# A change to a kernel

A Trainium2 kernel in Tile. Each change is traced through the code before it is run; then its result is given, and at the end why.

## The inputs

From the reference program:

~~~python
D_MODEL = 1024
BATCH = 1
SEQ = 512
DEPTH = 2
GRID_W = 64
CTX_LEN = 256
ATTN_BLOCK = 128
ROPE_BASE = 10000.0
RMS_EPS = 1e-6
DIFF_HEADS = 4
DIFF_HEAD_DIM = 64
NA_HEADS = 8
NA_HEAD_DIM = 64
NA_WIN_ROWS_MAX = 8
NA_WIN_COLS = 16
MLA_HEADS = 8
MLA_Q_RANK = 256
MLA_KV_RANK = 128
MLA_NOPE_DIM = 64
MLA_ROPE_DIM = 32
MLA_V_DIM = 64
RET_HEADS = 4
RET_QK_DIM = 64
RET_V_DIM = 128
RET_CHUNK = 128
N_EXPERTS = 16
EC_CAPACITY_FACTOR = 2
EXPERT_FF = 1024
DIFF_WIDTH = DIFF_HEADS * 2 * DIFF_HEAD_DIM
NA_WIDTH = NA_HEADS * NA_HEAD_DIM
EVEN_IN = 3 * DIFF_WIDTH + 3 * NA_WIDTH
EVEN_OUT = DIFF_WIDTH + NA_WIDTH
MLA_QK_DIM = MLA_NOPE_DIM + MLA_ROPE_DIM
MLA_WIDTH = MLA_HEADS * MLA_V_DIM
RET_QK_WIDTH = RET_HEADS * RET_QK_DIM
RET_V_WIDTH = RET_HEADS * RET_V_DIM
ODD_IN = MLA_Q_RANK + MLA_KV_RANK + MLA_ROPE_DIM + 2 * RET_QK_WIDTH + 2 * RET_V_WIDTH
ODD_OUT = MLA_WIDTH + RET_V_WIDTH
N_EVEN = (DEPTH + 1) // 2
N_ODD = DEPTH // 2
~~~

The reference program's inputs, by name, type and shape:

~~~text
x: float32 [1, 512, 1024]
c: float32 [1, 1024]
ctx: float32 [1, 256, 1024]
c_ctx: float32 [1024]
ada_w: float32 [2, 1024, 6144]
ada_b: float32 [2, 6144]
norm_mix: float32 [2, 1024]
norm_ffn: float32 [2, 1024]
final_norm: float32 [1024]
even_w_in: float32 [1, 1024, 3072]
even_w_out: float32 [1, 1024, 1024]
diff_lambda: float32 [1, 4, 64]
diff_subln: float32 [1, 128]
na_rpb: float32 [1, 8, 15, 31]
odd_w_in: float32 [1, 1024, 1952]
odd_w_out: float32 [1, 1024, 1024]
mla_q_norm: float32 [1, 256]
mla_w_uq: float32 [1, 256, 768]
mla_kv_norm: float32 [1, 128]
mla_w_ukv: float32 [1, 128, 1024]
ret_decay_logit: float32 [1, 2, 4]
moe_router: float32 [2, 1024, 16]
moe_w1: float32 [2, 16, 1024, 1024]
moe_w3: float32 [2, 16, 1024, 1024]
moe_w2: float32 [2, 16, 1024, 1024]
~~~

## The kernel

This version passes the check below. Parts that the changes do not touch are left out, as marked.

~~~python
import math
from collections import deque
from contextlib import ExitStack
from itertools import islice
import numpy as np
import concourse.bass as bass
import concourse.tile as tile
from concourse import mybir
F32 = mybir.dt.float32
F32R = mybir.dt.float32r
U32 = mybir.dt.uint32
I32 = mybir.dt.int32
AF = mybir.ActivationFunctionType
OP = mybir.AluOpType
AX = mybir.AxisListType
# ... lines 16 to 20 left out
NE = 16
EPS = 1e-6
# ... lines 23 to 28 left out
NA_LAG = 2
# ... lines 30 to 33 left out
def _host_constants():
    f = np.float32
    c = {}
    c["ident"] = np.eye(128, dtype=f)
# ... lines 38 to 51 left out
    for kind, (c0, b) in enumerate(((0, 0), (16, 8), (48, 32))):
        cq = c0 + np.arange(128) // 8
        ck = b + np.arange(256) // 8
        st = np.clip(cq - 8, 0, 48)
        ok = (ck[None] >= st[:, None]) & (ck[None] < st[:, None] + 16)
        m[:, kind] = np.where(ok, 0.0, -1e30)
    c["namask"] = m
# ... lines 59 to 78 left out
def _host_arrays(inp):
# ... lines 80 to 110 left out
    a["moe_w1"] = g["moe_w1"]
    a["moe_w3"] = g["moe_w3"]
    a["moe_w2"] = g["moe_w2"]
    a.update(_host_constants())
# ... lines 115 to 121 stand in the diff
    with ExitStack() as root:
        perm = root.enter_context(tc.tile_pool(name="perm", bufs=1))
        dram = root.enter_context(tc.tile_pool(name="dram", bufs=1, space=DRAM))
        tri = root.enter_context(tc.tile_pool(name="tri", bufs=3, side="right", reuse_waits="tile"))
# ... lines 126 to 129 left out
        ident = perm.tile([P, P], F32, name="ident", tag="ident")
# ... lines 131 to 134 left out
        V.memset(eps, EPS)
# ... lines 136 to 139 left out
        V.tensor_scalar(subln, subln, SUB, None, op0=OP.mult)
# ... lines 141 to 144 left out
        rtile = {}
        def perm_rows(dr, i):
            ap = dr
            return bass.AP(ap.tensor, ap.offset + 16 * i * D, [[D, 16], [64 * D, 8], [1, D]])
# ... lines 149 to 165 stand in the diff
            br = wps[0].tile([P, 512], F32, name="adab", tag="br", bufs=1)
            bsrc = a["ada_b"][0:1, 0:2048]
            for h in range(2):
                S.dma_start(br[64 * h:64 * h + 64, :], bass.AP(bsrc.tensor, bsrc.offset + 512 * h, [[1024, 2], [0, 32], [1, 512]]))
            ps = pp.tile([P, 512], F32, name="ps_ada", tag="pv", bufs=1)
            ws = []
            for n in range(8):
                h, j = n // 4, n % 4
                w = wps[n % 4 // 2].tile([P, 2, 2, 512], F32, name="w_ada", tag="w")
                for kk in range(2):
                    src = a["ada_w"][0, (2 * j + kk) * P:(2 * j + kk + 1) * P, :]
                    ada_ins[7] = Y.dma_start(w[:, kk], bass.AP(src.tensor, src.offset + 512 * h, [[6 * D, P], [1024, 2], [1, 512]]))
                between(n)
                ws.append(w)
                if n >= 4 - 1 and j == 3:
                    hp = slice(64 * h, 64 * h + 64)
                    for k in range(8):
                        for m in range(2):
                            r = 64 * h + 32 * m
                            T.matmul(ps[r:r + 32, :], csil[:, k, :], ws[4 * h + k // 2][:, k % 2, m, :], start=(k == 0), stop=(k == 7))
                    row = sm.tile([P, 512], F32, name="mrow", tag="t2k", bufs=T2K)
                    V.tensor_tensor(row[hp], ps[hp], br[hp], op=OP.add)
                    pt = pp.tile([P, 4, P], F32, name="ps_adat", tag="tr", bufs=1)
                    for c4 in range(4):
                        T.transpose(pt[:, c4, 0:64], row[hp, c4 * P:(c4 + 1) * P], ident[hp, hp])
# ... lines 191 to 193 left out
                    for v in range(2):
                        ada_ins[8] = V.scalar_tensor_tensor(Asc[0][0][:, v, ks], modT[0][:, 1, v, ks], 1.0, norm_t[:, 0, ks], op0=OP.add, op1=OP.mult)
                    yield
        def ada(l, g, csil, wp, pp, sm):
            def load(k):
                w = wp.tile([P, 2048], F32, name="w_ada", tag="w")
                Y.dma_start(w, a["ada_w"][l, k * P:(k + 1) * P, g * 2048:(g + 1) * 2048])
                return w
            br = wp.tile([P, 512], F32, name="adab", tag="br", bufs=1)
            bsrc = a["ada_b"][l:l + 1, g * 2048:(g + 1) * 2048]
            S.dma_start(br, bass.AP(bsrc.tensor, bsrc.offset, [[512, 4], [0, 32], [1, 512]]))
            depth = 2
            ws = deque(load(k) for k in range(depth))
            yield
            ps = pp.tile([P, 512], F32, name="ps_ada", tag="mm")
            for k in range(8):
                w = ws.popleft()
                for j in range(4):
# ... lines 212 to 218 stand in the diff
            yield
            pt = pp.tile([P, 4, P], F32, name="ps_adat", tag="mm")
            for c4 in range(4):
                T.transpose(pt[:, c4, :], row[:, c4 * P:(c4 + 1) * P], ident)
            for c4 in range(4):
                src = pt[:, c4, :].rearrange("p (jh jl q) -> p jh jl q", jh=2, jl=2)[:, :, :, 0:2]
                dst = modT[l][:, 2 * g:2 * g + 2, :, c4::4].rearrange("p m v jl -> p m jl v")
                V.tensor_copy(dst, src)
            for s in range(2):
                if 1 + 3 * s in (2 * g, 2 * g + 1):
                    for v in range(2):
                        V.scalar_tensor_tensor(Asc[l][s][:, v, :], modT[l][:, 1 + 3 * s, v, :], 1.0, norm_t[:, 2 * s + l, :], op0=OP.add, op1=OP.mult)
            if g:
                for half in range(2):
                    j = 2 * (g - 1) + half
                    G.dma_start(garow[l][g - 1, :, half * 512:(half + 1) * 512], row[32 * j:32 * j + 2, :])
        def rstd_pow(dst, ssq, n):
            G.tensor_scalar(dst, ssq, 1.0 / n, EPS, op0=OP.mult, op1=OP.add)
            G.tensor_tensor(dst, dst, mhalf[:, :dst.shape[1]], op=OP.pow)
        def rstd_cols(dst, ssq, n):
            S.activation(dst, ssq, AF.Sqrt, bias=eps[:dst.shape[0]], scale=1.0 / n)
            V.reciprocal(dst, dst)
        def softmax_route(aff, nt, sm):
            mx = sm.tile([P, 4], F32, name="r_mx", tag="r_mx")[:, :nt]
            V.tensor_reduce(mx, aff, op=OP.max, axis=AX.X)
            V.tensor_tensor(aff, aff, mx.unsqueeze(2).to_broadcast([P, nt, 16]), op=OP.subtract)
            S.activation(aff, aff, AF.Exp)
            V.tensor_reduce(mx, aff, op=OP.add, axis=AX.X)
            V.reciprocal(mx, mx)
            V.tensor_tensor(aff, aff, mx.unsqueeze(2).to_broadcast([P, nt, 16]), op=OP.mult)
        def topk(affT, n, cap, vals, idx, sm):
            work = [sm.tile([16, 256], F32, name="tk_w", tag="tk_w")[:, :n] for _ in range(2)]
            iu = sm.tile([16, 64], U32, name="tk_i", tag="tk_i")[:, :cap]
            cur, late = affT, None
            for r in range(cap // 8):
                s = slice(8 * r, 8 * r + 8)
                V.max(vals[:, s], cur)
                if late is not None:
                    V.max_index(*late)
                late = iu[:, s], vals[:, s], cur
# ... lines 259 to 261 left out
            V.max_index(*late)
            V.tensor_copy(idx, iu)
        def load_unit(wp, wu, w_ap, c0, n, c1=None):
            m = n + (0 if c1 is None else 32)
            if n > P:
                u = [wu.tile([P, 8, m], F32R, name="wh", tag="wu") for _ in range(2)]
            else:
                t = wu.tile([P, 2, 8, n], F32R, name="wu", tag="wu")
                u = [t[:, 0], t[:, 1]]
            for c in range(0, m, P):
# ... lines 272 to 274 left out
                Y.dma_start(w, w_ap[:, src:src + b].rearrange("(k p) n -> p k n", p=P))
                split(u[0][:, :, c:c + b], u[1][:, :, c:c + b], w)
            return u
        def split(hi, lo, src):
            S.copy(hi, src)
# ... lines 280 to 292 left out
        def load_wout(name, pool, tag, ws, n):
            for q in range(len(ws), len(ws) + n):
                w = pool.tile([P, 2, D], F32, name="w_out", tag=tag)
                Y.dma_start(w, a[name][q * 256:(q + 1) * 256, :].rearrange("(k p) n -> p k n", p=P))
                ws.append(w)
        def split_wout(ws, order, slots, r):
# ... lines 299 to 302 left out
            for n, q in enumerate(order):
                wh = new("woh")
                for k in range(2):
                    S.copy(wh[:, k, :], ws[q][:, k, :])
                    yield
# ... lines 308 to 312 left out
        def pre0():
# ... lines 314 to 316 left out
            wu = st.enter_context(tc.tile_pool(name="p0u", bufs=4, reuse_waits="tile"))
# ... lines 318 to 331 left out
            with tc.tile_pool(name="p0q", bufs=2, space=PSUM, reuse_waits="tile") as pp, \
                    tc.tile_pool(name="p0o", bufs=1, side="right", reuse_waits="tile") as xo, \
                    tc.tile_pool(name="p0t", bufs=2, side="right", reuse_waits="tile") as sm:
# ... lines 335 to 341 left out
                out_phase(0, lambda i, j: cats[i // 2][:, j, :, i % 2 * P:i % 2 * P + P], parts, sp, xres, rows, xo, sm, pp, lambda: wl.ahead(NW[0][0] + 7, Y))
            return st, wl
        def mix0(st, st_h, wu, stage):
            hx = st_h.enter_context(tc.tile_pool(name="p0h", bufs=1, side="right", reuse_waits="tile"))
            pp = st.enter_context(tc.tile_pool(name="p0p", bufs=2, space=PSUM, reuse_waits="tile"))
            wp = st.enter_context(tc.tile_pool(name="p0w", bufs=2, reuse_waits="tile"))
            lo = st.enter_context(tc.tile_pool(name="p0a", bufs=1, reuse_waits="tile"))
            bp = st.enter_context(tc.tile_pool(name="p0b", bufs=1, reuse_waits="tile"))
            sm = st.enter_context(tc.tile_pool(name="p0s", bufs=2, reuse_waits="tile"))
            st_a = ExitStack()
            aw = st_a.enter_context(tc.tile_pool(name="p0aw", bufs=2, reuse_waits="tile"))
            csil = lo.tile([P, 8, 32], F32, name="csil", tag="csil")
            S.dma_start(csil, a["cp"])
            S.dma_start(ident, a["ident"])
            S.dma_start(norm_t, a["norm_t"])
            S.activation(csil, csil, AF.Silu)
# ... lines 358 to 360 left out
            xb = [wu.tile([P, 2, D], F32, name=f"xb{n}", tag="wu") for n in range(2)]
# ... lines 362 to 365 left out
            for h in range(4):
                if h == 1:
                    jobs += [("v", 1024, 256, "vv", 0), ("v", 1280, 256, "vv", 1)]
                jobs += [("q", 128 * h, P, "d", h), ("k", 512 + 128 * h, P, "d", h)]
            jobs += [("q", 1536, P, "n", 0), ("k", 2048, P, "n", 0), ("v", 2560, 256, "nv", 0), ("v", 2816, 256, "nv", 1)]
            for h in range(1, 4):
                jobs += [("q", 1536 + 128 * h, P, "n", h), ("k", 2048 + 128 * h, P, "n", h)]
            units, qk, cur = {}, {}, [0]
            rope_of = {}
            nvt = {}
            def prep(n):
                if n < len(jobs) and n not in units:
                    units[n] = load_unit(wp, wu, a["even_w_in"], jobs[n][1], jobs[n][2])
            def between(n):
                if n < 3:
                    for i in (2 * n, 2 * n + 1):
                        Y.dma_start(xt[i], perm_rows(a["x"], i) if i < 4 else a["ctx"][(i - 4) * P:(i - 3) * P, :])
                if n == UNIT0:
                    prep(0)
            with tc.tile_pool(name="p0ax", bufs=2, reuse_waits="tile") as ax:
                first = ada_first(csil, [aw, ax], pp, sm, between)
                for g in range(2):
# ... lines 388 to 394 left out
                    for k in range(4 * g, 4 * g + 4):
                        pt = pp.tile([P, 8, P], F32, name="ps_h", tag="S")
                        for i in range(6):
                            T.transpose(pt[:, i, :], xt[i][:, k * P:(k + 1) * P], ident)
                        for v, (n0, n1) in enumerate(((0, 512), (512, 768))):
                            h = sm.tile([P, 512], F32, name="h32", tag="t2k", bufs=T2K)[:, :n1 - n0]
                            A1, B1 = Asc[0][0][:, v, k:k + 1], modT[0][:, 0, v, k:k + 1]
                            act = S.activation(h, pt[:, n0 // P:n1 // P, :].rearrange("p a b -> p (a b)"), AF.Identity, bias=B1, scale=A1)
                            if k == 4 and v == 0:
                                behind = act
                            V.tensor_copy(hh[:, k, n0:n1], h)
                            (V if k % 2 else G).tensor_tensor(hl[:, k, n0:n1], h, hh[:, k, n0:n1].bitcast(F32), op=OP.subtract)
            after = [tc.issue_after(x.ins) for x in (ada_ins[7], ada_ins[8], behind)]
            lam = lo.tile([P, 4, 64], F32, name="lam", tag="lam")
            G.dma_start(lam, a["diff_lambda"].to_broadcast([P, 256]).rearrange("p (a b) -> p a b", a=4))
            nlam = lo.tile([P, 4], F32, name="nlam", tag="nlam")
            V.tensor_tensor(lam[:, 0::2, :], lam[:, 0::2, :], lam[:, 1::2, :], op=OP.mult)
            V.tensor_reduce(nlam[:, 0:2], lam[:, 0::2, :], op=OP.add, axis=AX.X)
            S.activation(nlam[:, 0:2], nlam[:, 0:2], AF.Exp)
            V.tensor_tensor(nlam[:, 2:3], nlam[:, 1:2], nlam[:, 0:1], op=OP.subtract)
            V.tensor_scalar(nlam[:, 3:4], nlam[:, 2:3], -LAM_INIT, None, op0=OP.add)
            def proj_t(wt, dst, scale, rope):
                wh, wl = wt
# ... lines 418 to 424 stand in the diff
                    S.activation(raw, px, AF.Copy, scale=scale)
                    V.stream_shuffle(sh, raw, [(i + 16) % 32 for i in range(32)])
                    G.tensor_tensor(raw, raw, rope[:, 0, :], op=OP.mult)
                    V.tensor_tensor(sh, sh, rope[:, 1, :], op=OP.mult)
                    G.tensor_tensor(raw, raw, sh, op=OP.add)
                    split(dst[:, 0, 0:512], dst[:, 1, 0:512], raw)
                else:
                    split_ps(dst[:, 0, 0:512], dst[:, 1, 0:512], px, scale)
# ... lines 433 to 439 stand in the diff
                wh, wl = wt
                for i in range(6):
                    pv = pp.tile([P, 256], F32, name="ps_pv", tag="mm")
# ... lines 443 to 449 stand in the diff
                    else:
                        V.tensor_copy(dst[:, i, 256 * u:256 * u + 256], pv)
            vv = bp.tile([P, 6, 512], F32, name="vv", tag="big")
            cT = [tri.tile([P, 2, 4, 256], F32, name=f"cT{g}", tag="t") for g in range(3)]
            def job(n):
                kind, _, _, tgt, idx = jobs[n]
# ... lines 456 to 459 left out
                if kind == "v":
                    if tgt == "vv":
                        tgt = vv
                    if tgt == "nv":
                        if idx == 0:
                            nvt["nv"] = bp.tile([P, 6, 512], F32, name="nv", tag="big")
                        tgt = nvt["nv"]
                    yield from proj_v(units.pop(n), tgt, idx)
                else:
                    dst = bp.tile([P, 2, 768], F32R, name="qk_" + kind, tag="qk", bufs=NQK)
                    yield from proj_t(units.pop(n), dst, 0.125 if kind == "q" else 1.0, rope_of["r"] if tgt == "d" else None)
                    qk[kind, tgt, idx] = dst
            def dense(n):
                for _ in range(n):
                    fill.append(job(cur[0]))
                    cur[0] += 1
            with tc.tile_pool(name="p0d", bufs=2, reuse_waits="tile") as dp:
                rope = dp.tile([P, 2, LX], F32, name="rope0", tag="rope0", bufs=1)
                with after[0], after[1], after[2]:
# ... lines 479 to 497 stand in the diff
            namask = np_.tile([P, 3, 256], F32, name="namask", tag="namask", bufs=1)
            G.dma_start(namask, a["namask"])
            nvs = np_.tile([P, 3, 512], F32, name="nvs", tag="nvs", bufs=1)
            for j in range(3):
                G.dma_start(nvs[0:64, j, :], nv[64:128, j, :])
                G.dma_start(nvs[64:128, j, :], nv[0:64, j + 1, :])
            bt = [np_.tile([P, 2, 512], F32, name=f"bt{j}", tag=f"bt{j}", bufs=1) for j in range(2)]
# ... lines 505 to 516 stand in the diff
                        yield
# ... lines 518 to 524 stand in the diff
            return last
        fill = deque()
        fill2 = deque()
        turn = [0]
# ... lines 529 to 536 left out
        def run_fill(n):
            while n > 0:
                turn[0] += 1
                if turn[0] % 3 == 0:
                    step(fill2)
                elif step(fill):
                    n -= 1
                elif not step(fill2):
                    return
                else:
                    n -= 2
        def drain(both=False):
            while fill:
                run_fill(1)
            if both:
                while step(fill2):
                    pass
        def weave(units, n_a, n_b, n_c, lag=1):
            late = deque()
            for u in list(units) + [None] * lag:
                if u is not None:
                    u[0]()
                    run_fill(n_a)
                late.append(u)
                if len(late) > lag:
                    prev = late.popleft()
                    for b in prev[1]:
                        b()
# ... lines 565 to 574 stand in the diff
                k0 = 0 if i < 4 else 512
                n = nk // P
                qs = slice(i * P, (i + 1) * P)
                d = {}
                def A():
                    pr = []
# ... lines 581 to 588 stand in the diff
                        p = dp.tile([P, 768], F32, name="dp", tag="dp", bufs=3)
                        S.activation(p[:, :nk], ps[:, :nk], AF.Exp, bias=st[:, i, c:c + 1], accum_out=st[:, i, 2 + c:3 + c])
                        pr.append(p)
                    V.reciprocal(st[:, i, 4:5], st[:, i, 3:4])
# ... lines 593 to 602 stand in the diff
                        if g0 == 0:
                            V.tensor_copy(d["at"][:, g0:g1, :], pt[:, :g1 - g0, :])
                        else:
# ... lines 606 to 635 stand in the diff
                for _ in late.popleft():
                    pass
        BAND = (0, 64, 192, 256)
        OFF = (16, 8, 8, 0)
        KIND = (0, 1, 1, 2)
        def na_pair(hp, q, kk, nv, nvs, bt, cnt, namask, cT, pp, sm, np_):
            VT = ((nv, 0), (nvs, 0), (nvs, 1), (nv, 2))
            tz = np_.tile([P, 2, 384], F32, name="tz", tag="tz", bufs=1)
            G.dma_start(tz, a["rpb_u"][2 * hp:2 * hp + 2].rearrange("h p n -> p h n"))
            acc_ = {}
            def unit(i):
# ... lines 647 to 649 left out
                def A():
                    st = np_.tile([P, 2, 3], F32, name="nst", tag="nst", bufs=4)
                    ps = pp.tile([P, 2, 512], F32, name="ps_n", tag="S")
                    if i < 4:
                        if i != 2:
                            acc_["b"] = bt[cnt[0] % 2]
                            cnt[0] += 1
                            o8 = OFF[i] * 8
                            G.tensor_tensor(acc_["b"][:, :, 0:256], tz[:, :, o8:o8 + 256], namask[:, KIND[i], :].unsqueeze(1).to_broadcast([P, 2, 256]), op=OP.add)
                        b = acc_["b"]
                    qs = slice(i * P, (i + 1) * P)
                    for n0, k0 in ((0, BAND[i]), (256, 512)) if i < 4 else ((0, 512),):
                        mm3p([(ps[:, e, n0:n0 + 256], q[r, 0, qs], q[r, 1, qs], kk[r, 0, k0:k0 + 256], kk[r, 1, k0:k0 + 256]) for e, r in enumerate(HALF)])
                    if i >= 4:
                        V.tensor_reduce(st[:, :, 0], ps[:, :, 0:256], op=OP.max, axis=AX.X, negate=True)
                    d["sp"] = []
                    for e in range(2):
                        sp = np_.tile([P, 512], F32, name="nsp", tag="nsp", bufs=2 + 2 * NA_LAG)
                        if i < 4:
                            V.tensor_tensor_reduce(sp, ps[:, e, :], b[:, e, :], -1.0, 3e38, OP.add, OP.min, st[:, e, 0:1])
# ... lines 670 to 672 left out
                        d["sp"].append(sp)
                    V.reciprocal(st[:, :, 2], st[:, :, 1])
# ... lines 675 to 677 left out
                def B(e):
                    def f():
                        pt = tr_bank(pp)
                        for c in range(n):
                            T.transpose(pt[:, c, :], d["sp"][e][:, c * P:(c + 1) * P], ident)
# ... lines 683 to 685 left out
                        else:
                            S.copy(nt[:, :n, :], pt[:, :n, :])
                        d["nt"][e] = nt
                    return f
                def C():
# ... lines 691 to 694 left out
                    po, t0 = (acc_["x"], i) if i < 4 else (acc_["c"], i - 4)
                    for c in range(n):
                        for e in range(2):
                            h = 2 * hp + e
                            if i < 4:
                                vt, v0 = VT[i] if c < 2 else (nv, 2)
                            else:
                                vt, v0 = nv, 4
                            T.matmul(po[64 * e:64 * e + 64, t0 * P:(t0 + 1) * P], vt[:, v0 + c, h * 64:h * 64 + 64], d["nt"][e][:, c, :], start=(c == 0), stop=(c == n - 1))
                    if i == 3:
                        for g in range(2):
                            V.tensor_copy(cT[g][:, 1, hp, :], po[:, 256 * g:256 * g + 256])
# ... lines 707 to 713 stand in the diff
                    gidx=perm.tile([96, NE], I32, name="gidx", tag="gidx"),
                    gate=perm.tile([P, NE], F32, name="gate", tag="gate"),
                    gatc=perm.tile([64, NE], F32, name="gatc", tag="gatc"),
                    vals=perm.tile([16, 64], F32, name="tkvc", tag="tkvc"),
# ... lines 718 to 722 left out
        def load_g1(l, v, dst):
            S.dma_start(dst, garow[l][0, v:v + 1, :].to_broadcast([P, D]))
        def load_g2(l):
            if l:
                S.dma_start(rtile[1]["g2"].rearrange("p h n -> p (h n)"), garow[1][1, 0:1, :].to_broadcast([P, D]))
                return
            for v in range(2):
                n = 64 >> v
                for half in range(2):
                    S.dma_start(rtile[0]["g2"][n * half:n * half + n, v, :], garow[0][1, v:v + 1, half * 512:(half + 1) * 512].to_broadcast([n, 512]))
        def out_phase(l, cat, ws, sp, xres, rows, xo, sm, pp, early=None):
# ... lines 734 to 736 left out
            x1, xh, to, xT, xr, cs, ss, ra, cb, y = ({} for _ in range(10))
            def router_parts(v):
                ra[v], t = (xo.tile([P, 8, 16], F32, name=n, tag=f"{n}{v}") for n in ("ra", "rb"))
                cb[v] = xo.tile([P, 2, 16], F32, name="cb", tag=f"cb{v}")
                for dst, src in ((t, modT[l][:, 3, v, :]), (ra[v], Asc[l][1][:, v, :])):
                    G.tensor_tensor(dst, router[:, l], src.unsqueeze(2).to_broadcast([P, 8, 16]), op=OP.mult)
                V.tensor_reduce(cb[v][:, 0, :], t.rearrange("p k e -> p e k"), op=OP.add, axis=AX.X)
# ... lines 744 to 747 left out
            def csplit(i):
                cs[i] = [xo.tile([P, 8, P], F32R, name=n, tag=n, bufs=2) for n in ("ch", "cl")]
                for j in (1, 0) if l else (0, 1):
                    src, js = cat(i, j), slice(4 * j, 4 * j + 4)
                    S.copy(cs[i][0][:, js, :], src)
                    (G if j else V).tensor_tensor(cs[i][1][:, js, :], src, cs[i][0][:, js, :].bitcast(F32), op=OP.subtract)
            def mm(i, half):
# ... lines 755 to 757 left out
                def blocks(py, hs, n0, n1):
                    for n in range(n0, n1):
                        k = order[n]
                        mm3(py, cs[i][0][:, k, :], cs[i][1][:, k, :], ws[k][0][:, hs], ws[k][1][:, hs], n == 0, n == 7)
                if half == 0:
                    x1[i], xh[i], to[i] = rows(i)
                    ss[i] = sm.tile([P, 3], F32, name="ss", tag="ss", bufs=4)
                    y[i] = [pp.tile([P, 512], F32, name="ps_y", tag="mm", bufs=3) for _ in range(2 if i == nt - 1 else 1)]
# ... lines 766 to 772 left out
                elif i < nt - 1:
                    y[i].append(pp.tile([P, 512], F32, name="ps_y", tag="mm", bufs=3))
# ... lines 775 to 778 left out
                if v and not (i == nt - 1 and half):
                    S.copy(x1[i][:, hs], py)
# ... lines 781 to 783 left out
                (V if i == nt - 1 and half else G).tensor_tensor(x1[i][:, hs], x1[i][:, hs], xr[i][:, hs], op=OP.add)
                S.activation(xh[i][:, hs], x1[i][:, hs], AF.Square, accum_out=ss[i][:, half:half + 1])
            def stats(i):
                if to[i][0] is not None:
                    (Y if i == nt - 1 else G).dma_start(to[i][0], x1[i])
                r = ss[i][:, 2:3]
                V.tensor_tensor(r, ss[i][:, 0:1], ss[i][:, 1:2], op=OP.add)
                rstd_cols(r, r, D)
            def normed(i):
# ... lines 793 to 796 left out
                (Y if i == nt - 1 else G).dma_start(to[i][1], xh[i])
            def tr(i, q):
# ... lines 799 to 801 left out
                for c in range(4):
                    k = 4 * q + c
                    T.transpose(pt[:, c, :], x1[i][:, k * P:(k + 1) * P], ident)
                (S.copy if q else V.tensor_copy)(xT[i][:, 4 * q:4 * q + 4, :], pt)
# ... lines 806 to 939 left out
        class Weights:
            def __init__(self, l, ring, drop=0):
                self.l, self.ring, self.pos, self.ready, self.drop = l, deque(ring), 0, {}, drop
# ... lines 943 to 960 left out
        def moe_common(l, st, mw, nv, T):
            wst, wl = mw
            st.enter_context(wst)
            if nv:
                wp2 = st.enter_context(tc.tile_pool(name=f"m{l}v", bufs=nv, reuse_waits="tile"))
# ... lines 966 to 1014 left out
        def moe0(mw, nv):
# ... lines 1016 to 1018 left out
            with ExitStack() as st:
# ... lines 1020 to 1036 left out
                class Down:
                    def __init__(self, e, hT):
                        self.e, self.hT, self.hTc = e, hT, None
# ... lines 1040 to 1131 left out
        def moe1(mw, xacc, iota, nv):
            rt = rtile[1]
            T = Pinned
            with ExitStack() as st:
# ... lines 1136 to 1219 left out
                np_ = NE // 2
# ... lines 1221 to 1246 left out
        def pre1(x2, rs2):
# ... lines 1248 to 1259 left out
            with tc.tile_pool(name="p1q", bufs=2, space=PSUM, reuse_waits="tile") as pp, \
                    tc.tile_pool(name="p1t", bufs=2, side="right", reuse_waits="tile") as sm, \
                    tc.tile_pool(name="p1o", bufs=1, side="right", reuse_waits="tile") as xo:
# ... lines 1263 to 1323 left out
        def project1(st, pp, t, x2, rs2):
            hx = st.enter_context(tc.tile_pool(name="p1h", bufs=1, side="right", reuse_waits="tile"))
            wu = st.enter_context(tc.tile_pool(name="p1u", bufs=4, side="right", reuse_waits="tile"))
            wp = st.enter_context(tc.tile_pool(name="p1w", bufs=2, side="right", reuse_waits="tile"))
# ... lines 1328 to 1331 left out
            units = {}
# ... lines 1333 to 1342 left out
            def transpose(g):
                v = g // 2
                for i in (2 * g, 2 * g + 1):
                    V.tensor_scalar(dg[:, i, :], ident, rs2[:, i, 2:3], None, op0=OP.mult)
                for k2 in range(0, 8, 2):
                    pt = pp.tile([P, 2, 2, P], F32, name="ps_h", tag="mm")
                    for k in (k2, k2 + 1):
                        for i in range(2):
                            T.matmul(pt[:, k - k2, i, :], x2[2 * g + i][:, k * P:(k + 1) * P], dg[:, 2 * g + i, :], start=True, stop=True)
                    for k in (k2, k2 + 1):
                        cols = slice(256 * g, 256 * g + 256)
                        h = sm.tile([P, 256], F32, name="h32", tag="h32", bufs=4)
                        A1, B1 = Asc[1][0][:, v, k:k + 1], modT[1][:, 0, v, k:k + 1]
                        S.activation(h, pt[:, k - k2].rearrange("p a b -> p (a b)"), AF.Identity, bias=B1, scale=A1)
                        V.tensor_copy(hh[:, k, cols], h)
                        (G if k % 2 else V).tensor_tensor(hl[:, k, cols], h, hh[:, k, cols].bitcast(F32), op=OP.subtract)
# ... lines 1359 to 1379 left out
            for n in range(3):
# ... lines 1381 to 1385 left out
                raws.append(sm.tile([P, 768], F32, name="lraw", tag="lraw", bufs=3)[:, :w])
                sqs.append(sm.tile([P, 768], F32, name="lsq", tag="lsq", bufs=3)[:, :w])
# ... lines 1388 to 1425 left out
        def attend1(pp, t, lg, cmT, extra):
            cqT, ckT, krT, uq, ukv, rq1 = (t[n] for n in ("cqT", "ckT", "krT", "uq", "ukv", "rope1"))
            rqT, rkT, rv, rg = (t[n] for n in ("rqT", "rkT", "rv", "rg"))
            with ExitStack() as st:
# ... lines 1430 to 1476 left out
                def retain(h):
# ... lines 1478 to 1486 left out
                    hp, r0 = h // 2, 64 * (h % 2)
# ... lines 1488 to 1499 left out
                    po = pp.tile([P, 512], F32, name="ps_ro", tag="mm")
# ... lines 1501 to 1532 left out
                drain()
                dump("cmT0", cmT[0])
                dump("cmT1", cmT[1])
        def mla_pair(b, q, kk, mv, cmT, pp, ap):
            po = pp.tile([P, 512], F32, name="ps_o", tag="pv", bufs=1)
            def unit(i):
                d = {}
                def A():
                    st = ap.tile([P, 2, 4], F32, name="mst", tag="mst", bufs=4)
                    d["p"] = []
                    for e in range(2):
                        ps = pp.tile([P, 1024], F32, name="ps_s", tag="S")
                        for n0, n1 in ((0, 512), (512, 768)):
                            T.matmul(ps[:, n0:n1], q[e][:, i * P:(i + 1) * P], kk[e][:, n0:n1], start=True, stop=True)
                        V.tensor_reduce(st[:, e, 0:1], ps[:, :768], op=OP.max, axis=AX.X, negate=True)
                        p = ap.tile([P, 768], F32, name="mp", tag="mp", bufs=2 + 2 * MLA_W[3])
                        S.activation(p, ps[:, :768], AF.Exp, bias=st[:, e, 0:1], accum_out=st[:, e, 1:2])
                        d["p"].append(p)
                    V.reciprocal(st[:, :, 2], st[:, :, 1])
                    for e in range(2):
                        V.tensor_scalar(d["p"][e], d["p"][e], st[:, e, 2:3], None, op0=OP.mult)
                    d["at"] = ap.tile([P, 12, P], F32, name="mat", tag="mat", bufs=1)
                def B(g):
                    def f():
                        pt = pp.tile([P, 4, P], F32, name="ps_tr", tag="tr", bufs=1)
                        for c in range(4):
                            e, n = divmod(4 * g + c, 6)
                            T.transpose(pt[:, c, :], d["p"][e][:, n * P:(n + 1) * P], ident)
                        (V.tensor_copy if g == 1 else S.copy)(d["at"][:, 4 * g:4 * g + 4, :], pt)
                    return f
                def C():
                    for c in range(6):
                        for e in range(2):
                            h = 2 * b + e
                            T.matmul(po[64 * e:64 * e + 64, i * P:(i + 1) * P], mv[:, c, h * 64:h * 64 + 64], d["at"][:, 6 * e + c, :], start=(c == 0), stop=(c == 5))
                    if i == 3:
                        S.copy(cmT[:, b, :], po)
                return A, [B(g) for g in range(3)], C
# ... lines 1571 to 1586 left out
~~~

## The check

Each version is built for the chip and then run in the instruction-level simulator with its race detector on. The run must end, and the outputs must be finite and agree with the reference within bounds. A version can fail by a data race, a semaphore race, a deadlock, NaN or inf, wrong values, a read of memory that it has not written, or a refusal by the build. The simulator fills memory that was never written with NaN and refuses most reads of bytes that still belong to an earlier tile. Tile gives a tile its slot at its first write; tiles of one tag take their slots in the order in which the code first writes them, while other ready work may be reordered; a deadlock over slots is found when the kernel is built.

## Change 1, to the kernel above

~~~diff
--- before.py
+++ after.py
@@ -115,7 +115,7 @@
     return {n: np.ascontiguousarray(v) for n, v in a.items()}
 def _build(tc, a, out, dump=None, upto=99):
     nc = tc.nc
-    V, S, G, T, Y = nc.vector, nc.scalar, nc.gpsimd, nc.tensor, nc.sync
+    V, S, G, Y = nc.vector, nc.scalar, nc.gpsimd, nc.sync
     P = 128
     if dump is None:
         dump = lambda name, ap: None
@@ -149,17 +149,18 @@
         class Pinned:
             @staticmethod
             def matmul(*args, **kw):
-                return tc.keep_in_program_order(T.matmul(*args, **kw))
+                return tc.keep_in_program_order(nc.tensor.matmul(*args, **kw))
             @staticmethod
             def transpose(*args, **kw):
-                return tc.keep_in_program_order(T.transpose(*args, **kw))
-        class Pinned:
+                return tc.keep_in_program_order(nc.tensor.transpose(*args, **kw))
+        class T:
+            pin = False
             @staticmethod
             def matmul(*args, **kw):
-                return tc.keep_in_program_order(T.matmul(*args, **kw))
+                return (Pinned if T.pin else nc.tensor).matmul(*args, **kw)
             @staticmethod
             def transpose(*args, **kw):
-                return tc.keep_in_program_order(T.transpose(*args, **kw))
+                return (Pinned if T.pin else nc.tensor).transpose(*args, **kw)
         garow = [dram.tile([2, 2, D], F32, name=f"garow{l}", tag=f"garow{l}") for l in range(2)]
         ada_ins = {}
         def ada_first(csil, wps, pp, sm, between):
@@ -212,7 +213,8 @@
                     T.matmul(ps[32 * j:32 * j + 32, :], csil[:, k, :], w[:, j * 512:(j + 1) * 512], start=(k == 0), stop=(k == 7))
                 if k + depth < 8:
                     ws.append(load(k + depth))
-                yield
+                if k % 2:
+                    yield
             row = sm.tile([P, 512], F32, name="mrow", tag="t2k", bufs=T2K)
             V.tensor_tensor(row, ps, br, op=OP.add)
             yield
@@ -418,7 +420,8 @@
                 px = pp.tile([P, 512], F32, name="ps_px", tag="mm")
                 for k in range(8):
                     mm3(px, wh[:, k], wl[:, k], hh[:, k, 0:512], hl[:, k, 0:512], k == 0, k == 7)
-                    yield
+                    if k % 2:
+                        yield
                 if rope is not None:
                     raw = sm.tile([P, 512], F32, name="raw", tag="t2k", bufs=T2K)
                     sh = sm.tile([P, 512], F32, name="sh", tag="t2k", bufs=T2K)
@@ -433,7 +436,7 @@
                 pc = pp.tile([P, 256], F32, name="ps_pc", tag="mm")
                 for k in range(8):
                     mm3(pc, wh[:, k], wl[:, k], hh[:, k, 512:768], hl[:, k, 512:768], k == 0, k == 7)
-                    if k % 2:
+                    if k % 4 == 3:
                         yield
                 split_ps(dst[:, 0, 512:768], dst[:, 1, 512:768], pc, scale)
             def proj_v(wt, dst, u):
@@ -443,7 +446,7 @@
                     t = slice(i * P, (i + 1) * P)
                     for k in range(8):
                         mm3(pv, hh[:, k, t], hl[:, k, t], wh[:, k, :], wl[:, k, :], k == 0, k == 7)
-                        if k % 2:
+                        if k % 4 == 3:
                             yield
                     if i % 2:
                         S.copy(dst[:, i, 256 * u:256 * u + 256], pv)
@@ -479,19 +482,25 @@
                     Y.dma_start(rope, a["rope0"])
                     prep(1)
                 rope_of["r"] = rope
+                T.pin = True
+                for g in ((0, 1), (0, 2), (1, 0), (1, 1), (1, 2)):
+                    fill2.append(ada(*g, csil, aw, pp, sm))
                 dense(4)
                 drain()
+                pipe = Pipe(1, 2)
                 for h in range(4):
                     dense(2)
-                    for g in (((0, 1),), ((0, 2),), ((1, 0),), ((1, 1), (1, 2)))[h]:
-                        fill2.append(ada(*g, csil, aw, pp, sm))
-                    diff_head(h, qk["q", "d", h], qk["k", "d", h], vv, nlam, cT, pp, sm, dp)
+                    for i, u in enumerate(diff_head(h, qk["q", "d", h], qk["k", "d", h], vv, nlam, cT, pp, sm, dp)):
+                        if i == 2:
+                            run_late()
+                        pipe.push(u, 1, 1)
                     drain()
-                    run_late()
+                pipe.flush(0, 0)
             for g in range(3):
                 dump(f"caT{g}", cT[g][:, 0])
             dense(2)
             drain(True)
+            run_late()
             st_a.close()
             np_ = st.enter_context(tc.tile_pool(name="p0n", bufs=2, reuse_waits="tile"))
             nv = nvt["nv"]
@@ -505,12 +514,14 @@
             for b in bt:
                 G.memset(b[:, :, 256:512], 0.0)
             cnt = [0]
+            pipe = Pipe(2, 3)
             def pair(hp):
-                na_pair(hp, qk["q", "n", hp], qk["k", "n", hp], nv, nvs, bt, cnt, namask, cT, pp, sm, np_)
-                drain()
+                for u in na_pair(hp, qk["q", "n", hp], qk["k", "n", hp], nv, nvs, bt, cnt, namask, cT, pp, sm, np_):
+                    pipe.push(u, 0, 2)
             for hp in range(3):
                 dense(2)
                 pair(hp)
+                drain()
             def last(extra):
                 def later():
                     for _ in range(10):
@@ -518,7 +529,9 @@
                     yield from extra
                 fill.append(later())
                 pair(3)
+                pipe.flush(0, 2)
                 drain(True)
+                T.pin = False
                 for g in range(3):
                     dump(f"cnT{g}", cT[g][:, 1])
                 return cT
@@ -565,10 +578,30 @@
                         run_fill(n_b)
                     prev[2]()
                     run_fill(n_c)
+        class Pipe:
+            def __init__(self, lag_b, lag_c):
+                self.lags, self.units = (lag_b, lag_c), []
+            def push(self, u, n_a, n_c):
+                self.units.append(u)
+                if u is not None:
+                    u[0]()
+                run_fill(n_a)
+                b, c = (self.units[-1 - n] if len(self.units) > n else None for n in self.lags)
+                if b is not None:
+                    b[1][0]()
+                if c is not None:
+                    c[2]()
+                if b is not None:
+                    for x in b[1][1:]:
+                        x()
+                run_fill(n_c)
+            def flush(self, n_a, n_c):
+                for _ in range(self.lags[1]):
+                    self.push(None, n_a, n_c)
         def tr_bank(pp):
             return pp.tile([P, 4, P], F32, name="ps_tr", tag="tr", bufs=1)
         def diff_head(h, q, kk, vv, nlam, cT, pp, sm, dp):
-            au = dp.tile([P, 6, P], F32, name="au", tag="au", bufs=1)
+            au = []
             st = dp.tile([P, 6, 8], F32, name="dst", tag="dst")
             def unit(i):
                 nk = 768 if i < 4 else 256
@@ -581,8 +614,6 @@
                     pss = [pp.tile([P, 1024], F32, name="ps_s", tag="S") for _ in range(2)]
                     for n0 in range(0, nk, 512):
                         n1 = min(n0 + 512, nk)
-                        if n0:
-                            run_fill(1)
                         mm3p([(pss[c][:, n0:n1], q[r, 0, qs], q[r, 1, qs], kk[r, 0, k0 + n0:k0 + n1], kk[r, 1, k0 + n0:k0 + n1]) for c, r in enumerate(HALF)])
                     for c, ps in enumerate(pss):
                         V.tensor_reduce(st[:, i, c:c + 1], ps[:, :nk], op=OP.max, axis=AX.X, negate=True)
@@ -593,10 +624,11 @@
                     V.scalar_tensor_tensor(st[:, i, 5:6], st[:, i, 4:5], st[:, i, 2:3], nlam[:, 3:4], op0=OP.mult, op1=OP.mult)
                     V.scalar_tensor_tensor(pr[0][:, :nk], pr[1][:, :nk], st[:, i, 5:6], pr[0][:, :nk], op0=OP.mult, op1=OP.add)
                     d["p"] = pr[0]
-                    d["at"] = dp.tile([P, 6, P], F32, name="at", tag="at")
                 def B(g0):
                     g1 = min(g0 + 4, n)
                     def f():
+                        if g0 == 0:
+                            d["at"] = dp.tile([P, 6, P], F32, name="at", tag="at")
                         pt = tr_bank(pp)
                         for c in range(g0, g1):
                             T.transpose(pt[:, c - g0, :], d["p"][:, c * P:(c + 1) * P], ident)
@@ -606,30 +638,35 @@
                             S.copy(d["at"][:, g0:g1, :], pt[:, :g1 - g0, :])
                     return f
                 def C():
+                    if i == 0:
+                        au.append(dp.tile([P, 6, P], F32, name="au", tag="au", bufs=1))
                     po = pp.tile([P, P], F32, name="ps_o", tag="pv", bufs=1)
                     for c in range(n):
                         T.matmul(po, d["at"][:, c, :], vv[:, k0 // P + c, h * P:(h + 1) * P], start=(c == 0), stop=(c == n - 1))
-                    S.copy(au[:, i, :], po)
+                    S.copy(au[0][:, i, :], po)
+                    if i == 5:
+                        post()
                 return A, [B(g0) for g0 in range(0, n, 4)], C
-            weave([unit(i) for i in range(6)], 1, 1, 1)
-            aj = dp.tile([P, 6, P], F32, name="aj", tag="at")
-            G.tensor_tensor(aj, au, au, op=OP.mult)
-            V.tensor_reduce(st[:, :, 6], aj, op=OP.add, axis=AX.X)
-            V.scalar_tensor_tensor(st[:, :, 7], st[:, :, 2], EPS, st[:, :, 2], op0=OP.mult, op1=OP.mult)
-            V.scalar_tensor_tensor(st[:, :, 6], st[:, :, 6], 1.0 / P, st[:, :, 7], op0=OP.mult, op1=OP.add)
-            S.activation(st[:, :, 6], st[:, :, 6], AF.Sqrt)
-            V.reciprocal(st[:, :, 6], st[:, :, 6])
-            G.tensor_tensor(au, au, st[:, :, 6].unsqueeze(2).to_broadcast([P, 6, P]), op=OP.mult)
+            def post():
+                aj = dp.tile([P, 6, P], F32, name="aj", tag="at")
+                G.tensor_tensor(aj, au[0], au[0], op=OP.mult)
+                V.tensor_reduce(st[:, :, 6], aj, op=OP.add, axis=AX.X)
+                V.scalar_tensor_tensor(st[:, :, 7], st[:, :, 2], EPS, st[:, :, 2], op0=OP.mult, op1=OP.mult)
+                V.scalar_tensor_tensor(st[:, :, 6], st[:, :, 6], 1.0 / P, st[:, :, 7], op0=OP.mult, op1=OP.add)
+                S.activation(st[:, :, 6], st[:, :, 6], AF.Sqrt)
+                V.reciprocal(st[:, :, 6], st[:, :, 6])
+                G.tensor_tensor(au[0], au[0], st[:, :, 6].unsqueeze(2).to_broadcast([P, 6, P]), op=OP.mult)
+                late.append(tail())
             def tail():
                 yield
                 for g0, g1 in ((0, 4), (4, 6)):
                     pt = tr_bank(pp)
                     for i in range(g0, g1):
-                        T.transpose(pt[:, i - g0, :], au[:, i, :], ident)
+                        T.transpose(pt[:, i - g0, :], au[0][:, i, :], ident)
                     for g in range(g0 // 2, g1 // 2):
                         V.tensor_scalar(cT[g][:, 0, h, :], pt[:, 2 * g - g0:2 * g - g0 + 2, :].rearrange("p a b -> p (a b)"), subln, None, op0=OP.mult)
                     yield
-            late.append(tail())
+            return [unit(i) for i in range(6)]
         late = deque()
         def run_late():
             while late:
@@ -707,7 +744,7 @@
                     if i == 5:
                         S.copy(cT[2][:, 1, hp, :], po)
                 return A, [B(0), B(1)], C
-            weave([unit(i) for i in range(6)], 2, 1, 0, NA_LAG)
+            return [unit(i) for i in range(6)]
         def make_route_tiles(l):
             if l == 0:
                 rtile[0] = dict(
~~~

### Trace

1. The hunks, in order.
- `T` leaves the engine tuple. `Pinned` now calls `nc.tensor`, and a class `T` with `pin` dispatches `matmul` and `transpose`.
- `ada`, `proj_t` and `proj_v` yield less often. PSUM tag "mm" is involved.
- All five `ada` generators enter `fill2` before `dense(4)`. The diff heads go through `Pipe(1, 2)`, `run_late()` moves to `i == 2`, and a last `run_late()` follows `drain(True)`.
- The NA pairs go through `Pipe(2, 3)`, flushed in `last`, after which the pin is cleared.
- `class Pipe` is new.
- In `diff_head`, `au` becomes a list filled in `C`, `at` moves into `B(0)`, the closing work becomes `post()`, and an inner `run_fill(1)` goes.
- `na_pair` returns its units.

2. Does a name break? `Pinned.matmul` calls `nc.tensor.matmul`, so `T.matmul` -> `Pinned.matmul` -> engine does not recurse. `T.pin` inside the static method is the enclosing local class, bound when called. `moe1` sets its own `T = Pinned` and `moe_common` receives `T`. Every printed use of `T` is `matmul` or `transpose`. `post`, `late` and `Pipe` are looked up at call time, after `_build` defines them. Names resolve.

3. Are jobs ready when a head asks for them? Printed order: 0 q0, 1 k0, 2-3 vv, 4-5 d1, 6-7 d2, 8-9 d3, 10-11 n0, 12-13 nv, 14-15 n1. `dense(4)` and `drain()` give q0, k0, vv. Head 0 drains 4-5, head 1 drains 6-7, head 2 drains 8-9, head 3 drains 10-11, and the later `dense(2)` gives nv. NA pairs 0, 1 and 2 then drain 14-19. Each `qk[...]` lookup finds its key.

4. `Pipe(1, 2)` by hand. Push 0: A0, b and c are None. Push 1: A1, B0(0), B4(0). Push 2: A2, B0(1), C0, B4(1). A middle push n: A(n), B0(n-1), C(n-2), B4(n-1). Flush makes two None pushes: the first runs B of unit 5 and C4, the second runs C5. The list index `self.units[-1 - n]` counts the Nones correctly. For units 4 and 5, n is 2, so `range(0, 2, 4)` has one entry and `b[1][1:]` is empty.

5. Tag "dp", 3 slots. A(n) writes two; p0(n-1) is still unread because B(n-1) follows A(n), and p1(n-1) ended in A(n-1). Three live, three slots. Tag "S" has two tiles, both read inside A. These fit.

6. Tag "at", 2 slots (pool `bufs=2`). B0(n-1) writes a second tile while at(n-2) waits for C(n-2). At the head boundary, push (h+1, 1) runs B0 of (h+1, 0), then C(h, 5), then `post()` writing `aj`. Could `aj` lack a slot? The matmuls of C(h, 5), last readers of at(h, 5), are written before `aj`, so its slot frees; at(h+1, 0) holds the other. At push (h+1, 2) the next `at` takes the slot of `aj`, whose last reader, the `V.tensor_reduce`, is earlier. Every wait points backwards in program order.

7. `au`, 1 slot. C(h, 5) and `post()` happen in push (h+1, 1); `late` then holds `tail`. Before push (h+1, 2), `if i == 2: run_late()` emits the transposes and `cT` writes. Only then does C(h+1, 0) write the new `au`. For head 0, `late` is empty at i = 2. All six `au[0][:, i, :]` are written before `post` squares them. Tag "dst" has two slots: st(h) lives to push (h+1, 1), beside st(h+1). Columns 2 and 3 come from `accum_out` before use. Correct contents in both.

8. The last head: `pipe.flush(0, 0)` lies inside the `with` of p0d, but its tail runs in `run_late()` after p0d has closed. Does that read another tile's bytes? `au` was written inside. Between the close and the tail come only `dense(2)` and `drain(True)`, whose printed tiles belong to the pools `bp`, `sm`, `aw`, `wp`, `wu` and `pp`, all open already and outside the bytes of p0d. The next printed pool, p0n, opens after `run_late()`. Its writes over the old bytes of `au` must wait for a release that depends on all accessors, and the transposes are traced before them. Whether the builder refuses an access made after the `with` is not printed; nothing printed shows a refusal. This is the residual risk.

9. vv and nv share "big" with one slot. nv is first written by job 12, after the flush has traced C(3, 5), the last reader of vv. The tail touches neither. No circular wait.

10. PSUM: "S" 2 x 2 banks, "mm" 2, "tr" 1, "pv" 1, together 8 banks. Now `ada` also runs beside jobs 0-3. `ps_ada` holds one "mm" across yields and a job's px, pc or pv holds the other. `pt` of `ada` is first written after `V.tensor_tensor(row, ps, br)`, and pc after px is evacuated. At most two are live, including in the first drain. Only yields went, no matmul, so `start=(k == 0)` and `stop=(k == 7)` still pair. Four 32-column `ada` groups share a bank but sit in different quadrants, which the Trainium skill's PSUM page gives as independent groups.

11. `ada` started early: inputs `csil` and `norm_t` exist since `ada_first`. "w" has two slots, and `load(k + 2)` follows the matmuls of k. `row` uses "t2k" across a yield beside raw and sh; T2K is left out. Even with two slots, sh would wait for `row`, whose transposes need only an "mm" bank freed by raw's activation, so the chain ends. All generators finish in `drain(True)` before `st_a.close()`.

12. `Pipe(2, 3)`: push n does A(n), B0(n-2), C(n-3), B1(n-2). "nsp" has 2 + 2*2 = 6 slots for units n, n-1, n-2: full, not over. `nt` may have three live at B0(n-2) before C(n-3); its allocation is left out. Were it two slots, the B0 copy would wait for C(n-3), whose matmuls follow the B0 transposes on TensorE and need only earlier nt tiles and "pv". The B1 transposes then wait on "tr", freed by that copy. No cycle.

13. Across NA pairs: `acc_` and `d` are per pair or unit, C stays in unit order, so C(hp, 5) copies out its bank before C(hp+1, 0) needs "pv". `tz` has one slot and is read only in A, all traced before the next pair's DMA. `bt` is rewritten only in A, with tracked dependencies. Three Nones in the flush reach the last C, where `S.copy(cT[2][:, 1, hp, :], po)` completes cT before `return cT`.

14. Pinned order: does TensorE in program order close a loop with ACT, DVE or the DMAs? Steps 5 to 13 find slot waits only on earlier accessors, apart from the hypothetical ones in steps 11 and 12, which end too. Pinning adds only backward edges.

15. Weighing: no certain fault appears. The riskiest access is the last head's `au` read after p0d closes, covered by `run_late()` preceding `st_a.close()` and the opening of p0n. A refusal there, or a slot problem in an unprinted allocation, is possible but unsupported. The forecast is that the version passes.

Verdict before the run: it passes the check (chance of passing: 75 in 100).

### Result

The version passed the check. It also gave the right result on a Trainium2 chip.

## Why change 1 passed

A near version deadlocked:

~~~text
DeadlockException: Deadlock detected!
Tile au_1432 (needed by I-1621, InstTensorCopy from kernel.py::643) is waiting for a slot of tag 'au' (without tag= or offset=, a tile's tag is its name) of pool 'p0d' (bufs=1); all of that tag's slots are held by au_1024.
Tile wu_2287 (needed by I-2290, InstTensorCopy from kernel.py::281) is waiting for a slot of tag 'wu' (without tag= or offset=, a tile's tag is its name) of pool 'p0u' (bufs=4); all of that tag's slots are held by wu_1460, wu_1677, wu_1899, wu_2099.
Tile ps_o_1696 (needed by I-1697, InstMatmult from kernel.py::152) is waiting for a slot of tag 'pv' of pool 'p0p' (bufs=1); all of that tag's slots are held by ps_o_1614.
[cut]
~~~

From that version to this one (the hunks that bear on the fault; 5 others are left out):

~~~diff
--- before.py
+++ after.py
@@ -492,5 +492,5 @@
                     dense(2)
                     for i, u in enumerate(diff_head(h, qk["q", "d", h], qk["k", "d", h], vv, nlam, cT, pp, sm, dp)):
-                        if i == 4:
+                        if i == 2:
                             run_late()
                         pipe.push(u, 1, 1)
@@ -638,8 +639,10 @@
                     return f
                 def C():
+                    if i == 0:
+                        au.append(dp.tile([P, 6, P], F32, name="au", tag="au", bufs=1))
                     po = pp.tile([P, P], F32, name="ps_o", tag="pv", bufs=1)
                     for c in range(n):
                         T.matmul(po, d["at"][:, c, :], vv[:, k0 // P + c, h * P:(h + 1) * P], start=(c == 0), stop=(c == n - 1))
-                    S.copy(au[:, i, :], po)
+                    S.copy(au[0][:, i, :], po)
                     if i == 5:
                         post()
~~~

The tightest place is the hand-over of `au`, one slot of p0d. With `Pipe(1, 2)`, push (h+1, 1) runs the last C of head h, and `post()` appends `tail()`, whose transposes are the last readers of the old `au`. Push (h+1, 2) runs C(h+1, 0), whose `S.copy(au[0][:, i, :], po)` first writes the next `au`. `if i == 2:` with `run_late()` before `pipe.push(u, 1, 1)` is thus the one place that puts the tail between them.

The near version had `if i == 4:`, so C of units 0 and 1 was traced before the tail. Its message says au_1432 waits for tag 'au' held by au_1024: likely head 1's copy and head 0's tile. ps_o_1696 waits for 'pv' held by ps_o_1614: likely the next C's matmul, since the blocked copy never frees the bank. With `T.pin = True` that matmul stands ahead of the tail's transposes on TensorE, so the cycle likely closes there.

The check's text states that a slot is given at first write; that it is freed only after its last accessor is inferred here, and agrees with the message. By that rule, where `au.append(...)` stands should not matter, since the first write is in C either way (not run separately).

The trace in hindsight. Step 7 decided it: it placed `run_late()` between `post()` and the new `au`, the point the near version's message names. One step has false words. Step 8 says "Between the close and the tail come only `dense(2)` and `drain(True)`"; three `dump(...)` calls stand there too, no-ops by default. Recounts of slots, banks, jobs and pushes hold.

Step 8's doubt about a read of `au` after its pool closed is settled: the build accepted it and the run passed. Step 11 rested on the left-out T2K, steps 12 and 13 on left-out `nt` and `po` allocations; the pass shows no deadlock there, though not their sizes. The chip result was right as well.

To carry over. When a software pipeline delays the stage that finishes a single-slot tile, check that deferred readers of the old tile are traced before the push whose late stage first writes the new one, above all where TensorE is pinned to program order.
